# Up-projection of the FFN: one more block pair on the seven-product scheme, its weight sums formed by accumulating DMAs in a tile held in the idle residual space, and retuned split and generator timing

A Trainium2 kernel in Tile, reviewed for correctness before it was run.

## The reference

~~~python
import math
import jax, jax.numpy as jnp
from jax import lax
import numpy as np
D_MODEL = 2048
BATCH = 1
SEQ = 256
DEPTH = 2
GRID_W = 64
N_MIXERS = 2
HEAD_DIM = 128
A_HEADS = 16
A_KV_HEADS = 4
ROPE_THETA = 10000.0
A_Q_BLOCK = 128
A_QKV_WIDTH = (A_HEADS + 2 * A_KV_HEADS) * HEAD_DIM
B_GROUPS = ((128, 1), (512, 4), (2048, 16))
B_HEADS_PER_GROUP = 8
B_Q_BLOCK = 64
B_WIDTH = len(B_GROUPS) * B_HEADS_PER_GROUP * HEAD_DIM
B_QKV_WIDTH = 3 * B_WIDTH
REL_BUCKETS = 32
REL_MAX_DISTANCE = 1024
D_FF = 5632
CONV_WIDTH = 3
EPS = 1e-6
NEG_INF = -1e30
N_A_LAYERS = (DEPTH + 1) // 2
N_B_LAYERS = DEPTH // 2
kernel_name = "hybrid_axial_gqa_dilated_convffn_encoder"
def rms_norm(x, gain):
    xf = x.astype(jnp.float32)
    y = xf * lax.rsqrt(jnp.mean(xf * xf, axis=-1, keepdims=True) + EPS) * gain.astype(jnp.float32)
    return y.astype(x.dtype)
def axial_rope(x):
    seq = x.shape[1]
    rows = seq // GRID_W
    row_ids = jnp.repeat(jnp.arange(rows, dtype=jnp.float32), GRID_W)
    col_ids = jnp.tile(jnp.arange(GRID_W, dtype=jnp.float32), rows)
    half = HEAD_DIM // 2
    quarter = half // 2
    inv_freq = ROPE_THETA ** (-jnp.arange(quarter, dtype=jnp.float32) / quarter)
    def rot(xs, pos):
        ang = pos[:, None] * inv_freq[None, :]
        cos = jnp.cos(ang)[None, :, None, :]
        sin = jnp.sin(ang)[None, :, None, :]
        x1, x2 = xs[..., :quarter], xs[..., quarter:]
        return jnp.concatenate([x1 * cos - x2 * sin, x2 * cos + x1 * sin], axis=-1)
    return jnp.concatenate([rot(x[..., :half], row_ids), rot(x[..., half:], col_ids)], axis=-1)
def mixer_a(h, w_qkv, w_o, q_gain, k_gain):
    b, s, _ = h.shape
    qkv = h @ w_qkv
    nq = A_HEADS * HEAD_DIM
    nk = A_KV_HEADS * HEAD_DIM
    q = qkv[..., :nq].reshape(b, s, A_HEADS, HEAD_DIM)
    k = qkv[..., nq:nq + nk].reshape(b, s, A_KV_HEADS, HEAD_DIM)
    v = qkv[..., nq + nk:].reshape(b, s, A_KV_HEADS, HEAD_DIM)
    q = axial_rope(rms_norm(q.astype(jnp.float32), q_gain)).astype(h.dtype)
    k = axial_rope(rms_norm(k.astype(jnp.float32), k_gain)).astype(h.dtype)
    grp = A_HEADS // A_KV_HEADS
    nblk = s // A_Q_BLOCK
    qb = q.reshape(b, nblk, A_Q_BLOCK, A_KV_HEADS, grp, HEAD_DIM).transpose(1, 0, 2, 3, 4, 5)
    scale = HEAD_DIM ** -0.5
    def attend(q_blk):
        logits = jnp.einsum('bqkgd,bskd->bkgqs', q_blk, k).astype(jnp.float32) * scale
        p = jax.nn.softmax(logits, axis=-1).astype(v.dtype)
        return jnp.einsum('bkgqs,bskd->bqkgd', p, v)
    o = lax.map(attend, qb)
    o = o.transpose(1, 0, 2, 3, 4, 5).reshape(b, s, nq)
    return o @ w_o
def t5_bucket(rel):
    nb = REL_BUCKETS // 2
    max_exact = nb // 2
    base = jnp.where(rel > 0, nb, 0)
    n = jnp.abs(rel)
    nf = jnp.maximum(n, 1).astype(jnp.float32)
    large = max_exact + (jnp.log(nf / max_exact) / math.log(REL_MAX_DISTANCE / max_exact)
                         * (nb - max_exact)).astype(jnp.int32)
    large = jnp.minimum(large, nb - 1)
    return base + jnp.where(n < max_exact, n, large)
def dilated_group(q, k, v, rel_bias_g, window, dilation):
    b, s, h, d = q.shape
    half_span = window // (2 * dilation)
    L = s // dilation
    nblk = -(-L // B_Q_BLOCK)
    Lp = nblk * B_Q_BLOCK
    kv_len = B_Q_BLOCK + 2 * half_span
    qs = q.reshape(b, L, dilation, h, d)
    ks = k.reshape(b, L, dilation, h, d)
    vs = v.reshape(b, L, dilation, h, d)
    qs = jnp.pad(qs, ((0, 0), (0, Lp - L), (0, 0), (0, 0), (0, 0)))
    pad_kv = ((0, 0), (half_span, Lp - L + half_span), (0, 0), (0, 0), (0, 0))
    ks = jnp.pad(ks, pad_kv)
    vs = jnp.pad(vs, pad_kv)
    blk_start = jnp.arange(nblk) * B_Q_BLOCK
    key_idx = blk_start[:, None] + jnp.arange(kv_len)[None, :]
    kb = ks[:, key_idx]
    vb = vs[:, key_idx]
    qb = qs.reshape(b, nblk, B_Q_BLOCK, dilation, h, d)
    rel = jnp.arange(kv_len)[None, :] - half_span - jnp.arange(B_Q_BLOCK)[:, None]
    bias = rel_bias_g[t5_bucket(rel * dilation)].astype(jnp.float32).transpose(2, 0, 1)
    key_pos = key_idx - half_span
    valid = (jnp.abs(rel) <= half_span)[None] & ((key_pos >= 0) & (key_pos < L))[:, None, :]
    scale = d ** -0.5
    logits = jnp.einsum('bnqchd,bnkchd->bnchqk', qb, kb).astype(jnp.float32) * scale + bias[None, None, None]
    logits = jnp.where(valid[None, :, None, None], logits, NEG_INF)
    m = jnp.max(logits, axis=-1, keepdims=True)
    p = jnp.exp(logits - m)
    l = jnp.sum(p, axis=-1, keepdims=True)
    o = jnp.einsum('bnchqk,bnkchd->bnqchd', p.astype(v.dtype), vb).astype(jnp.float32)
    l_t = l[..., 0].transpose(0, 1, 4, 2, 3)
    o = o / l_t[..., None]
    log_z = (m[..., 0] + jnp.log(l[..., 0])).transpose(0, 1, 4, 2, 3)
    o = o.reshape(b, Lp, dilation, h, d)[:, :L].reshape(b, s, h, d)
    log_z = log_z.reshape(b, Lp, dilation, h)[:, :L].reshape(b, s, h)
    return o, log_z
def mixer_b(h, w_qkv, w_o, rel_bias):
    b, s, _ = h.shape
    n_g = len(B_GROUPS)
    hg = B_HEADS_PER_GROUP
    qkv = (h @ w_qkv).reshape(b, s, n_g, 3, hg, HEAD_DIM)
    outs, log_zs = [], []
    for g, (window, dil) in enumerate(B_GROUPS):
        o, lz = dilated_group(qkv[:, :, g, 0], qkv[:, :, g, 1], qkv[:, :, g, 2],
                              rel_bias[:, g * hg:(g + 1) * hg], window, dil)
        outs.append(o)
        log_zs.append(lz)
    wts = jax.nn.softmax(jnp.stack(log_zs, axis=0), axis=0)
    y = jnp.concatenate([wts[g][..., None] * outs[g] for g in range(n_g)], axis=2)
    y = y.reshape(b, s, B_WIDTH).astype(h.dtype)
    return y @ w_o
def conv_ffn(h, w_up, conv_w, conv_b, w_down):
    u = h @ w_up
    c = u.shape[-1]
    pad = CONV_WIDTH // 2
    u = lax.conv_general_dilated(u, conv_w[:, None, :].astype(u.dtype), window_strides=(1,),
                                 padding=((pad, pad),), dimension_numbers=('NWC', 'WIO', 'NWC'),
                                 feature_group_count=c) + conv_b
    gate, val = jnp.split(u, 2, axis=-1)
    return (jax.nn.silu(gate) * val) @ w_down
def setup_inputs(seed: int = 0) -> dict:
    key = jax.random.key(seed)
    ks = jax.random.split(key, 16)
    f32 = jnp.float32
    nrm = lambda k, shape, sc: jax.random.normal(k, shape, f32) * sc
    return {
        "x": jax.random.normal(ks[0], (BATCH, SEQ, D_MODEL), f32),
        "a_w_qkv": nrm(ks[1], (N_A_LAYERS, D_MODEL, A_QKV_WIDTH), D_MODEL ** -0.5),
        "a_w_o": nrm(ks[2], (N_A_LAYERS, A_HEADS * HEAD_DIM, D_MODEL), (A_HEADS * HEAD_DIM) ** -0.5),
        "a_q_gain": 1.0 + nrm(ks[3], (N_A_LAYERS, HEAD_DIM), 0.02),
        "a_k_gain": 1.0 + nrm(ks[4], (N_A_LAYERS, HEAD_DIM), 0.02),
        "b_w_qkv": nrm(ks[5], (N_B_LAYERS, D_MODEL, B_QKV_WIDTH), D_MODEL ** -0.5),
        "b_w_o": nrm(ks[6], (N_B_LAYERS, B_WIDTH, D_MODEL), B_WIDTH ** -0.5),
        "rel_bias": nrm(ks[7], (REL_BUCKETS, len(B_GROUPS) * B_HEADS_PER_GROUP), 0.5),
        "mix_norm": 1.0 + nrm(ks[8], (DEPTH, D_MODEL), 0.02),
        "ffn_norm": 1.0 + nrm(ks[9], (DEPTH, D_MODEL), 0.02),
        "w_up": nrm(ks[10], (DEPTH, D_MODEL, 2 * D_FF), D_MODEL ** -0.5),
        "conv_w": nrm(ks[11], (DEPTH, CONV_WIDTH, 2 * D_FF), CONV_WIDTH ** -0.5),
        "conv_b": nrm(ks[12], (DEPTH, 2 * D_FF), 0.01),
        "w_down": nrm(ks[13], (DEPTH, D_FF, D_MODEL), D_FF ** -0.5),
        "final_norm": 1.0 + nrm(ks[14], (D_MODEL,), 0.02),
    }
def reference(x, a_w_qkv, a_w_o, a_q_gain, a_k_gain, b_w_qkv, b_w_o, rel_bias,
              mix_norm, ffn_norm, w_up, conv_w, conv_b, w_down, final_norm):
    h = x
    for i in range(DEPTH):
        hn = rms_norm(h, mix_norm[i])
        j = i // N_MIXERS
        if i % N_MIXERS == 0:
            h = h + mixer_a(hn, a_w_qkv[j], a_w_o[j], a_q_gain[j], a_k_gain[j])
        else:
            h = h + mixer_b(hn, b_w_qkv[j], b_w_o[j], rel_bias)
        h = h + conv_ffn(rms_norm(h, ffn_norm[i]), w_up[i], conv_w[i], conv_b[i], w_down[i])
    return rms_norm(h, final_norm)
_drawn_inputs = setup_inputs
def setup_inputs(seed=0):
    import zlib
    import numpy as np
    out = dict(_drawn_inputs(seed))
    spreads = {}
    factors = {'a_q_gain': 8.0,
     'a_k_gain': 8.0,
     'mix_norm': 8.0,
     'conv_b': 5.507,
     'final_norm': 21.625,
     'ffn_norm': 4.929,
     'rel_bias': 3.565}
    for name, (base, spread) in spreads.items():
        noise = np.random.default_rng([zlib.crc32(name.encode()), seed]).standard_normal(out[name].shape)
        drawn = base * np.exp(spread * noise) if base else spread * noise
        out[name] = __import__('jax').numpy.asarray(drawn.astype(out[name].dtype))
    for name, factor in factors.items():
        out[name] = (out[name] * factor).astype(out[name].dtype)
    return out
~~~

## The kernel before

This version passed the check below.

Parts that the change does not touch are left out, as marked.

~~~python
from contextlib import ExitStack
from functools import partial
import concourse.bass as bass
import concourse.tile as tile
from concourse import mybir
from concourse._compat import with_exitstack
F32 = mybir.dt.float32
F32R = mybir.dt.float32r
AF = mybir.ActivationFunctionType
ALU = mybir.AluOpType
AX = mybir.AxisListType
P = 128
D = 2048
NT = 256
NKT = D // P
EPS = 1e-6
NPAIR = 11
NROW = 32 * NPAIR
HALVES = ((0, 6), (6, 11))
SCALE = 128.0 ** -0.5
NRAW, NHL = 4, 4
AHEAD = 60
UP = 2, 4, 6, 8
MIX = (0, 1), (0, 2), (1, 1), (1, 2)
MIX_ORDER = (1, 0), (2, 0), (3, 0), (1, 1), (2, 1), (0, None), (3, 1)
EVEN = range(0, 16, 2)
UP_ORDER = (1, 0), (2, 0), (3, 0), (0, None), (1, 1), (2, 1), (3, 1)
NWARM = 11
QC = [(q, c) for q in range(4) for c in range(4)]
BY_POOL, BY_ACT, BY_DVE = QC[:7], QC[7:13], QC[13:]
@with_exitstack
def tile_encoder(ctx: ExitStack, tc: tile.TileContext, x, xT, w_a, w_ao, q_gain, k_gain, w_b, w_bo,
                 rel_bias, gains, w_up, conv, w_down, final_norm, rope, ident_c, onehot, out):
    nc = tc.nc
    PS = bass.MemoryType.PSUM
    cpool = ctx.enter_context(tc.tile_pool(name="cpool", bufs=1))
    hpool = ctx.enter_context(tc.tile_pool(name="hpool", bufs=1))
    spool = ctx.enter_context(tc.tile_pool(name="spool", bufs=1))
    small = ctx.enter_context(tc.tile_pool(name="small", bufs=2))
    accp = ctx.enter_context(tc.tile_pool(name="accp", bufs=4, space=PS))
    psp = ctx.enter_context(tc.tile_pool(name="psp", bufs=4, space=PS))
    dpool = ctx.enter_context(tc.tile_pool(name="dpool", bufs=1, space=bass.MemoryType.DRAM))
    ident = cpool.tile([P, P], F32, name="ident")
    gain = cpool.tile([P, 4, NKT], F32, name="gain")
    nhalf = cpool.tile([P, 8], F32, name="nhalf")
    act0 = cpool.tile([P, 8], F32, name="act0")
    nc.gpsimd.memset(nhalf, -0.5)
    nc.scalar.dma_start(gain, gains)
    nc.scalar.activation(act0, nhalf, AF.Copy)
    nc.gpsimd.dma_start(ident, ident_c)
    h = {}
    small.tile([P, 8], F32, name="space", bufs=1)
# ... lines 53 to 56 left out
    def h_cols(c0, c1):
        i = c0 // 1024
        if i not in h:
            h[i] = hpool.tile([P, 2, 1024], F32, tag=f"h{i}", name=nm("h"))
        return h[i][:, :, c0 % 1024:(c1 - 1) % 1024 + 1]
    def h_of(n):
        return h_cols(n * 512, (n + 1) * 512)
    away = [dpool.tile([P, 2, 1024], F32, name=f"away{i}") for i in range(2)]
    more, splits = [False], [0]
    def put_away(i):
        nc.gpsimd.dma_start(away[i], h.pop(i))
    def fetch(i):
        nc.gpsimd.dma_start(h_cols(1024 * i, 1024 * i + 1024), away[i])
    def new_split():
        splits[0] += 1
        if more[0] and splits[0] % 3 == 0:
            t = hpool.tile([P, 4, 512], F32R, tag=f"h{splits[0] // 3 % 2}", name=nm("w"))
            return t[:, :2], t[:, 2:]
        return [spool.tile([P, 2, 512], F32R, tag=t, name=nm(t), bufs=NHL) for t in ("wh", "wl")]
    def ps_tile():
        return psp.tile([P, 512], F32, tag="ps", name=nm("ps"))
    turn = [0]
    def copy(o, i):
        turn[0] ^= 1
        if turn[0]:
            nc.scalar.activation(o, i, AF.Copy)
        else:
            nc.vector.tensor_copy(o, i)
    pending, spare, beside = [], [], []
    def start(gen):
        if next(gen, StopIteration) is not StopIteration:
            pending.append(gen)
    def step(mid=False):
        if mid:
            beside[:] = [g for g in beside if next(g, StopIteration) is not StopIteration]
            return
        while pending:
            if next(pending[0], StopIteration) is not StopIteration:
                return
            pending.pop(0)
        if spare and next(spare[0], StopIteration) is StopIteration:
            spare.pop(0)
    def drain(keep=0):
# ... lines 100 to 104 left out
    def raw_tile():
        count[0] += 1
        if extra[0] and count[0] % 3 == 0:
            pool, tags = extra[0]
            tags.append(tags.pop(0))
            return pool.tile([P, 2, 512], F32, tag=tags[0], name=nm("raw"), bufs=2 if len(tags) == 1 else 1)
        return spool.tile([P, 2, 512], F32, tag="raw", name=nm("raw"), bufs=NRAW)
    newest, evac = [None], [None]
    def of_m(x, m):
        return x[m] if isinstance(x, tuple) else x[:, m * P:(m + 1) * P]
    def feed(accs, lhs, kg, wap, first, last, by_m=False, pieces=1, mid=None, begun=()):
        raws, w = [], 2048 // pieces
        for i in range(max(pieces, 2)):
            if pieces < 4 or i % 2 == 0:
                raws.append(raw_tile())
            w = min(w, 1024)
            r = raws[-1].rearrange("p a c -> p (a c)")
            k = i % 2 if pieces == 4 else 0
            nc.sync.dma_start(r[:, k * w:(k + 1) * w], wap[:, i * w:(i + 1) * w])
            if mid is not None:
                mid(i)
        def mms(order):
            for m, kt in order:
                (wh, wl), j = hls[kt // 2], kt % 2
                xh, xl = lhs[4 * kg + kt][:2]
                st, sp = first and kt == 0 and m not in begun, last and kt == 3
                xh, xl = of_m(xh, m), of_m(xl, m)
                nc.tensor.matmul(accs[m], xh, wh[:, j, :], start=st, stop=False)
                nc.tensor.matmul(accs[m], xh, wl[:, j, :], start=False, stop=False)
                nc.tensor.matmul(accs[m], xl, wh[:, j, :], start=False, stop=sp)
        hls = []
        for s in range(2):
            wh, wl = new_split()
            r = raws[s]
            with tc.high_priority(offset=AHEAD):
                for i in range(max(pieces // 2, 1)):
                    c = slice(i, i + 1) if pieces == 4 else slice(0, 2)
                    nc.scalar.activation(wh[:, c], r[:, c], AF.Copy)
                    newest[0] = nc.vector.tensor_tensor(wl[:, c], r[:, c], wh[:, c].bitcast(F32), ALU.subtract)
            hls.append((wh, wl))
            if not by_m:
                for kt in (2 * s, 2 * s + 1):
# ... lines 147 to 150 left out
    def new_acc():
        return [accp.tile([P, 512], F32, tag="acc", name=nm("acc")) for _ in range(2)]
    def project(w, n, lhs, kgs, by_m=False):
        accs = new_acc()
        for i, kg in enumerate(kgs):
            end = i == len(kgs) - 1
            feed(accs, lhs, kg, w[n, kg], i == 0, end, by_m and end)
        return accs
    def fast_unit(acc, pick, wap0, wap1, begun, end, spot):
        def load(wap, i):
            r = raw_tile()
            nc.sync.dma_start(r.rearrange("p a c -> p (a c)"), wap[:, i * 1024:(i + 1) * 1024])
            return r
        b11, b21, b22, b12 = load(wap0, 0), load(wap0, 1), load(wap1, 1), load(wap1, 0)
        t1, t2, t4 = (b11, b22, b21) if spot is None else (spot(i) for i in range(3))
        sums = {3: (t1, b11, b12), 5: (b12, b12, b22), 7: (t2, t1, b22), 6: (t4, t2, b21)}
        for i, (q, r) in enumerate(((1, b11), (2, b21), (3, b22), (5, t1), (7, b12), (6, t2), (4, t4))):
            wh, wl = new_split()
            with tc.high_priority(offset=AHEAD):
                if q in sums:
                    nc.vector.tensor_tensor(*sums[q], ALU.add)
                nc.scalar.activation(wh, r, AF.Copy)
                newest[0] = nc.vector.tensor_tensor(wl, r, wh.bitcast(F32), ALU.subtract)
            xh, xl = pick[q]
            for j in range(2):
                st = q not in begun and j == 0
                sp = q in end and j == 1
                a, b = (x[j] if isinstance(x, tuple) else x[:, j] for x in (xh, xl))
                nc.tensor.matmul(acc[q], a, wh[:, j], start=st, stop=False)
                nc.tensor.matmul(acc[q], a, wl[:, j], start=False, stop=False)
                nc.tensor.matmul(acc[q], b, wh[:, j], start=False, stop=sp)
            begun.add(q)
            if spot is not None:
                step(i % 2 == 0)
    def fold(acc, n0, n1, one, two):
        def hs(m, n):
            return h_of(n)[:, m]
        tt = nc.vector.tensor_tensor
        a, v, w, c = one[:, 0], one[:, 1], two[:, 0], two[:, 1]
        nc.scalar.activation(a, acc[1], AF.Copy)
        yield
        tt(v, acc[6], a, ALU.subtract)
        tt(w, acc[7], v, ALU.add)
        yield
        tt(c, acc[5], v, ALU.add)
        tt(v, acc[5], w, ALU.add)
        yield
        tt(hs(0, n0), hs(0, n0), a, ALU.add)
        tt(hs(1, n0), hs(1, n0), w, ALU.subtract)
        yield
        tt(hs(0, n1), hs(0, n1), c, ALU.add)
        tt(hs(1, n1), hs(1, n1), v, ALU.add)
    def fold_away(acc, side, one, two):
        tt = nc.vector.tensor_tensor
        a, w, c, v = one[:, 0], one[:, 1], two[:, 0], two[:, 1]
        if side == 0:
            nc.scalar.activation(a, acc[1], AF.Copy)
            tt(v, acc[6], a, ALU.subtract)
            tt(w, acc[7], v, ALU.add)
            tt(c, acc[5], v, ALU.add)
            tt(v, acc[5], w, ALU.add)
            tt(a, acc[2], a, ALU.add)
            tt(w, acc[4], w, ALU.subtract)
        else:
            tt(c, acc[3], c, ALU.add)
            tt(v, acc[8], v, ALU.add)
    def pair(wd, ns, lhs, order, spot, folds, post, hurry=0, ready=None):
        (a2, a4), (a3, a8) = new_acc(), new_acc()
        acc, begun = {2: a2, 3: a3, 4: a4, 8: a8}, set()
        sides = [a2, a4], [a3, a8]
        fasts = [kg for kg, side in order if side is None]
        added, done = [], []
        def finish(side):
            added.append(side)
            if post is not None:
                return add_residual(sides[side], ns[side])
            if side == 0:
                done[:] = folds()
            fold_away(acc, side, *done)
            c = ns[side] * 512
            nc.gpsimd.dma_start(away[c // 1024][:, :, c % 1024:c % 1024 + 512], done[side], accum_op=ALU.add)
        def closing():
            yield from fold(acc, *ns, *folds())
            for side in range(2 if post else 0):
                yield
                while side not in added:
                    yield
                post(ns[side])
        for i, (kg, side) in enumerate(order):
            while ready is not None and kg not in ready:
                step()
            if i == 1 and post is not None and 1 not in h:
# ... lines 243 to 270 left out
    def project_last(w, n, lhs, kgs, first_done, last_done):
# ... lines 272 to 275 left out
        for kg in kgs[-2:]:
            hls = []
            for i in range(2):
                raw = raw_tile()
                wh, wl = (spool.tile([P, 2, 512], F32R, tag=t, name=nm(t), bufs=NHL) for t in ("wh", "wl"))
# ... lines 281 to 303 left out
        last_done(accs[1], parts)
    def project2(w, n0, n1, lhs, kgs, late, first_done, hook=None, cuts=(), drained=()):
        a0, a1 = new_acc(), new_acc()
        cuts = (0, *cuts, len(kgs) - late, len(kgs))
# ... lines 308 to 344 left out
    def pair_tile(pool, shape, tag, bufs=1, whole=False):
        if whole:
            return pool.tile(shape, F32, tag=tag + "h", name=nm(tag), bufs=bufs), None
        return tuple(pool.tile(shape, F32R, tag=tag + c, name=nm(tag + c), bufs=bufs) for c in "hl")
    def new_hT(kt):
        t = hpool.tile([P, 2 * NT], F32R, tag=f"x{kt}", name=nm("xh"))
        return t[:, :NT], t[:, NT:], t
    def pair_slot(kt, shape, dt=F32, name="pr"):
        return hpool.tile(shape, dt, tag=f"a{kt // 2}", name=nm(name))
    def new_slots(kts):
# ... lines 355 to 359 left out
        return slots
    def sumsq_cols(ss, n, junk):
        for m in range(2):
            nc.scalar.activation(junk(), h_of(n)[:, m], AF.Square,
                                 accum_out=ss[:, m, n:n + 1])
    def quad_tile(pool, tag, bufs=1):
        return pool.tile([P, 4, 8, 32], F32, tag=tag, name=nm("quad"), bufs=bufs)
    def wide_tile(pool, tag, bufs=1):
        return pool.tile([P, 8, P], F32, tag=tag, name=nm("wide"), bufs=bufs)
# ... lines 369 to 379 left out
    def quad_place(o, quad, which, pool):
        for i in which:
# ... lines 382 to 385 left out
            else:
                nc.scalar.activation(dst, src, AF.Copy)
    def late_transpose(hT, n, g, pool, tag, new_quad):
        def put(kt, src):
            hT[kt] = new_hT(kt)
# ... lines 391 to 424 left out
    def rsqrt_mean(dst, ss, n, eps=EPS):
        w = ss.shape[-1]
        ms = small.tile([P, w], F32, tag="ms", name=nm("ms"))
        nc.vector.tensor_scalar(ms, ss, 1.0 / n, eps, op0=ALU.mult, op1=ALU.add)
        nc.gpsimd.tensor_tensor(dst, ms, nhalf[:, :w], ALU.pow)
    warm = spool.tile([P, 2, 512], F32R, tag="wl", name="warm", bufs=NHL)
# ... lines 431 to 434 left out
    def finish_rstd(ss):
        tot = small.tile([P, 2], F32, tag="tot", name=nm("tot"))
        nc.vector.tensor_reduce(tot, ss, axis=AX.X, op=ALU.add)
        rstd = small.tile([P, 2], F32, tag="rstd", name=nm("rstd"))
# ... lines 439 to 444 left out
    def new_ss():
        return small.tile([P, 2, 4], F32, tag="ss", name=nm("ss"))
    def junk_of(pool):
        return lambda: pool.tile([P, 512], F32, tag="junk", name=nm("junk"))
    def load_taps(l):
        cr = spool.tile([P, 3, P], F32, tag="cr", name=nm("cr"), bufs=1)
        cw = spool.tile([P, NROW], F32, tag="cw", name=nm("cw"), bufs=1)
# ... lines 452 to 454 left out
        def turn():
            yield
            t = ps_tile()
            for a in range(3):
                w = min(P, NROW - a * P)
                nc.tensor.transpose(t[:, a * P:a * P + w], cr[:w, a, :], ident[:w, :w])
            nc.vector.tensor_copy(cw, t[:, :NROW])
        return cw, turn()
    def evac_scaled(pool, accs, rstd, bufs=2):
        o = pool.tile([P, 2, 512], F32, tag="stg", name=nm("stg"), bufs=bufs)
        for m in range(2):
            evac[0] = nc.scalar.activation(o[:, m, :], accs[m], AF.Copy, scale=rstd[:, m:m + 1])
        return o
    def sums_begun(lhs, kg, r, st, wait=0):
        for _ in range(wait):
            yield
        for j in range(4):
            hi, lo = lhs[4 * kg + j][:2]
            with tc.issue_after(newest[0].ins):
                nc.vector.tensor_tensor(r[:, j], hi.bitcast(F32), lo.bitcast(F32), ALU.add)
            if j == 1:
                yield
        v = r.rearrange("p (b j) (m t) -> p b j m t", b=2, m=2)
        st = st.rearrange("p i (j t) -> p i j t", j=2)
        a11, a21, a12, a22 = v[:, 0, :, 0], v[:, 0, :, 1], v[:, 1, :, 0], v[:, 1, :, 1]
        yield
        for o, x, y in ((0, a21, a22), (2, a21, a11), (1, a11, st[:, 0]), (3, a12, st[:, 1])):
            nc.vector.tensor_tensor(st[:, o], x, y, ALU.subtract)
        yield
    def sums_made(lhs, kg, at, st, picks):
        own = [pair_slot(at + 2 * i, [P, 4, 2, P], F32R, "s") for i in range(2)]
        split_in_order(*own, st.rearrange("p i (j t) -> p i j t", j=2))
        pick = {q: tuple(tuple(lhs[4 * kg + b + j][i][:, m * P:(m + 1) * P] for j in range(2)) for i in range(2))
                for q, b, m in ((1, 0, 0), (2, 2, 0), (4, 2, 1))}
        for q, i in ((5, 0), (6, 1), (7, 2), (3, 3)):
            pick[q] = own[0][:, i], own[1][:, i]
        picks[kg] = pick
    def sums(lhs, kg, at, r, st, picks):
        yield from sums_begun(lhs, kg, r, st)
        sums_made(lhs, kg, at, st, picks)
    def up_pair(w, ns, lhs, order, picks, junk, fold_tile, first_done):
        (a2, a4), (a3, a8) = new_acc(), new_acc()
        acc, begun = {2: a2, 3: a3, 4: a4, 8: a8}, set()
        sides = (a2, a4), (a3, a8)
        tt = nc.vector.tensor_tensor
        for i, (kg, side) in enumerate(order):
            later = {s for _, s in order[i + 1:]}
            if side is None:
                acc.update({q: ps_tile() for q in (1, 5, 6, 7)})
                end = [q for q, s in ((1, None), (5, None), (6, None), (7, None), (2, 0), (4, 0), (3, 1))
                       if not later & {None, s}]
                fast_unit(acc, picks[kg], w[ns[0], kg], w[ns[1], kg], begun, end, None)
            else:
                mine = ((2, 4), (3, 8))[side]
                feed(sides[side], lhs, kg, w[ns[side], kg], not begun.issuperset(mine),
                     not later & {side, None}, begun=[m for m in range(2) if mine[m] in begun])
                begun.update(mine)
            if 0 in begun or not begun >= {1, 2} or later & {0, None}:
                continue
            begun.add(0)
            a, t = junk(), fold_tile()
            v, w_ = t[:, 0], t[:, 1]
            nc.scalar.activation(a, acc[1], AF.Copy)
            with tc.issue_after(newest[0].ins):
                tt(v, acc[6], a, ALU.subtract)
                tt(w_, acc[7], v, ALU.add)
                tt(a2, a2, a, ALU.add)
                tt(a4, a4, w_, ALU.subtract)
            first_done((a2, a4))
            tt(v, acc[5], v, ALU.add)
            tt(w_, acc[5], w_, ALU.add)
# ... lines 526 to 528 left out
    def ffn(l, hT, ss_in, cw, g_next, last, side=None):
        with tc.tile_pool(name=nm("fpool"), bufs=1) as fp:
            junk = junk_of(fp)
            next_space[0] = fp, ("quad", 2), ("cv", 1)
            quad_tile(fp, "quad", 2)
            wide_tile(fp, "cv")
            fp.tile([P, 6, 2, P], F32R, tag="sx", name=nm("sx"), bufs=2)
# ... lines 536 to 538 left out
            part = small.tile([P, 2], F32, tag="part", name=nm("part"), bufs=1)
# ... lines 540 to 543 left out
            def load_fin():
                for n in range(4):
                    fins.append(hpool.tile([P, 512], F32, tag=f"x{n}", name=nm("fin")))
# ... lines 547 to 550 left out
            def u_tile(i):
                return fp.tile([P, 4 * 2 * 129], F32, tag=f"u{i}", name=nm("u"))
# ... lines 553 to 555 left out
            def folds():
                return [fp.tile([P, 2, 512], F32, tag=t, name=nm("fold")) for t in ("stg", "st")]
            def st_tile():
                return fp.tile([P, 2, 512], F32, tag="st", name=nm("fold"))
# ... lines 560 to 565 left out
            def conv(blk):
# ... lines 567 to 573 left out
                for j in range(4):
# ... lines 575 to 578 left out
                    if j == 1:
                        yield
            def turned(s, u, at_once=False):
                quad = quad_tile(fp, "quad", 2)
                for m in range(2):
# ... lines 584 to 594 left out
            def gate_gen(accs, blk, value):
# ... lines 596 to 598 left out
                if value is not None:
# ... lines 600 to 603 left out
                    yield from product(value)
            def product(value):
                n, u, cv, cg, _, _ = value
                yield from conv((n, u, cv))
                nc.vector.tensor_tensor(cv, cg, cv, ALU.mult)
            def value_gen(accs, blk, gate, last):
# ... lines 610 to 619 left out
                yield from turned(s, blk[1])
                wait = 5 if last is None or gate[0] + 1 in UP else 4 if gate[0] in UP else 2
                if gate[0] + 1 in UP and last is not None and last[5] // 4 in fast:
                    for _ in range(wait):
# ... lines 624 to 651 left out
            def combined(cv, k0):
                v = cv.rearrange("p (b j) (m t) -> p b j m t", b=2, m=2)
                st = fp.tile([P, 4, 2, P], F32, tag="quad", name=nm("st"), bufs=2)
                a11, a21, a12, a22 = v[:, 0, :, 0], v[:, 0, :, 1], v[:, 1, :, 0], v[:, 1, :, 1]
                for o, x, y in ((0, a21, a22), (2, a21, a11), (1, a11, st[:, 0]), (3, a12, st[:, 1])):
                    nc.vector.tensor_tensor(st[:, o], x, y, ALU.subtract)
                own = [pair_slot(k0 + 2 * i, [P, 4, 2, P], F32R, "s") for i in range(2)]
                sx = fp.tile([P, 6, 2, P], F32R, tag="sx", name=nm("sx"), bufs=2)
                hA, lA, hB, lB = sx[:, 0:2], sx[:, 2:4], sx[:, 4], sx[:, 5]
                split_in_order(*own, st)
                split_in_order(hA, lA, v[:, :, :, 0])
                split_in_order(hB, lB, a22)
                pick = {1: (hA[:, 0], lA[:, 0]), 2: (hA[:, 1], lA[:, 1]), 4: (hB, lB)}
                for q, i in ((5, 0), (6, 1), (7, 2), (3, 3)):
                    pick[q] = own[0][:, i], own[1][:, i]
                return pick, v, sx
            def plain_too(k0, spot, v, sx):
                c = pair_slot(spot, [P, 2, 2, P], F32R, "c")
# ... lines 670 to 674 left out
            def flush(value):
                yield
                yield from product(value)
                ready.add("u")
                yield
                yield
                yield from act_split(value)
            def next_u():
                us.append(us.pop(0))
                return us[0]
            picks = {}
            kgs = list(range(4))
            ready = set()
            for hf, (p0, p1) in enumerate(HALVES):
# ... lines 689 to 693 left out
                for p in range(p0, p1):
                    k0 = 4 * (p - p0)
                    cg = fp.tile([P, 4, NT], F32, tag="cg", name=nm("cg"))
                    cv = fp.tile([P, 4, NT], F32, tag="cv", name=nm("cv"))
                    gate, value = (p, next_u(), cg), (NPAIR + p, next_u(), cv, cg, slots, k0)
                    def gate_done(accs, gate=gate, last_value=last_value):
                        gen = gate_gen(accs, gate, last_value)
                        if gate[0] in UP:
                            next(gen)
                            beside.append(gen)
                        else:
                            start(gen)
                    first = partial(sums, hT, 0, 16, cg, cv, picks)
                    if p == p0 and hf == 1:
                        sums_made(hT, 0, 16, early[1], picks)
                    if p == 0:
                        va = project2(w_up[l], 0, NPAIR, hT, kgs, 1, gate_done, None, (), [first])
                    elif p in UP:
                        va = up_pair(w_up[l], (p, NPAIR + p), hT, UP_ORDER, picks, junk, st_tile, gate_done)
                    else:
                        gate_done(project(w_up[l], p, hT, kgs))
                        va = project(w_up[l], NPAIR + p, hT, kgs)
                    extra[0] = fp, ["raw2"]
                    more[0] = True
                    start(value_gen(va, value, gate, last_value))
                    last_value = value
                    if p == 1 and side is not None:
                        spare.append(side())
                more[0] = False
                start(flush(last_value))
                def post(n):
                    if hf == 1 and last:
                        for m in range(2):
                            hs = h_of(n)[:, m]
                            nc.scalar.activation(junk(), hs, AF.Square, accum_out=ss[:, m, n:n + 1])
                            nc.gpsimd.tensor_tensor(hs, hs, fin(n * 512, (n + 1) * 512), ALU.mult)
                        if n == 2:
                            nc.vector.tensor_reduce(part, ss[:, :, :3], axis=AX.X, op=ALU.add)
                            nc.vector.tensor_scalar(part, part, 1.0 / D, EPS, op0=ALU.mult, op1=ALU.add)
                    elif hf == 1:
                        sumsq_cols(ss, n, junk)
                        start(late_transpose(hTn, n, g_next, fp, "cg", lambda: quad_tile(fp, "quad", 2)))
                def done(accs, n):
                    add_residual(accs, n)
                    post(n)
                def square_into(hs, sc):
                    nc.vector.scalar_tensor_tensor(junk()[:, :hs.shape[-1]], hs, 1.0, hs, ALU.mult, ALU.mult,
                                                   accum_out=sc)
                def root(sc, base):
                    ms = small.tile([P, 1], F32, tag="ms", name=nm("ms"))
                    nc.vector.tensor_scalar(ms, sc, 1.0 / D, base, op0=ALU.mult, op1=ALU.add)
                    r = small.tile([P, 1], F32, tag="rstd", name=nm("rstd"))
# ... lines 746 to 748 left out
                def put(m, c0, c1, how, r):
# ... lines 750 to 752 left out
                    elif how == "act":
                        nc.scalar.activation(hs, hs, AF.Copy, scale=r)
                    else:
                        nc.vector.tensor_scalar(hs, hs, r, None, op0=ALU.mult)
                def send(m, c0, c1, eng):
                    eng.dma_start(outv[m, :, c0:c1], h_cols(c0, c1)[:, m])
                def first_out(acc):
# ... lines 760 to 765 left out
                    put(0, 1024, 1536, "act", r)
                    send(0, 0, 1024, nc.sync)
                    send(0, 1024, 2048, nc.sync)
                def last_out(acc, parts):
                    hs = h_of(3)[:, 1]
                    nc.vector.tensor_tensor(hs, acc, hs, ALU.add)
                    s2 = small.tile([P, 2], F32, tag="s2", name=nm("s2"), bufs=1)
# ... lines 773 to 775 left out
                    base = small.tile([P, 1], F32, tag="base", name=nm("base"), bufs=1)
# ... lines 777 to 796 left out
                if hf == 0:
                    for ns in (0, 1), (2, 3):
                        if ns[0] == 2:
                            early = [fp.tile([P, 4, NT], F32, tag=t, name=nm(t)) for t in ("cg", "cv")]
# ... lines 801 to 828 left out
        return hTn, ss
    def out_proj(w, slots, kgs, late, g_next, junk, pool, tag, new_quad, cuts=(), units=None):
        hTn, ss = {}, new_ss()
        def post(n):
# ... lines 833 to 894 left out
    def heads_T_dve(o, s, pool, tag):
        hi, lo = o
        t = hi if lo is None else pool.tile([P, 4, NT], F32, tag=tag, name=nm("tT"))
# ... lines 898 to 904 left out
    def mixer_a():
        with tc.tile_pool(name="apool", bufs=1) as ap:
# ... lines 907 to 909 left out
            rp = ap.tile([P, 2, 2, P], F32, tag="pTh", name="rp", bufs=4)
            gbs = ap.tile([P, 4, P], F32, tag="pTl", name="gbs", bufs=4)
            tabs = {}
            rstd = []
            def tables():
                nc.sync.dma_start(rp, rope)
                for i, (nme, g) in enumerate((("k", k_gain), ("q", q_gain))):
                    gb = gbs[:, i, :]
                    nc.sync.dma_start(gb, g.partition_broadcast(P))
                    ct = ap.tile([P, 2, P], F32, name="ct_" + nme)
                    st = ap.tile([P, 2, P], F32, name="st_" + nme)
# ... lines 921 to 928 left out
            def load_xT(n):
                xt = ap.tile([P, 4, NT], F32, tag=("qTh", "qTl", "vh", "vl")[n], name=nm("xt"))
# ... lines 931 to 965 left out
            def qk_post(accs, which, keep, scale=1.0, spread=False):
                s = evac_scaled(ap, accs, rstd[0], 1)
                ct, st = tabs[which]
                ssq = small.tile([P, 8], F32, tag="ssq", name=nm("ssq"))
                r = small.tile([P, 8], F32, tag="rqk", name=nm("rqk"), bufs=3)
                ro = ap.tile([P, 2, 512], F32, tag="ro", name=nm("ro"))
                t2 = ap.tile([P, 2, 512], F32, tag="t2", name=nm("t2"))
                sq = None if spread else pair_slot(16, [P, 2, 512], name="sq")
                for m in range(2):
                    if not spread:
                        nc.scalar.activation(sq[:, m, :], accs[m], AF.Square, scale=rstd[0][:, m:m + 1])
                    else:
                        for a in range(4):
                            nc.scalar.activation(junk()[:, :P], accs[m][:, a * P:(a + 1) * P], AF.Square,
                                                 scale=rstd[0][:, m:m + 1], accum_out=ssq[:, 4 * m + a:4 * m + a + 1])
                rv, sv = (t.rearrange("p m (a c) -> p m a c", a=4) for t in (ro, s))
                for m in range(2):
                    t5, s5 = (t[:, m, :].rearrange("p (a f e c) -> p a f e c", a=4, f=2, e=2) for t in (t2, s))
                    st5 = st[:, m, :].rearrange("p (f e c) -> p f e c", f=2, e=2)
                    for e in range(2):
                        nc.gpsimd.tensor_tensor(t5[:, :, :, e, :], s5[:, :, :, 1 - e, :],
# ... lines 987 to 989 left out
                yield
                with tc.high_priority(offset=AHEAD if which == "q" else 0):
                    nc.vector.tensor_tensor(ro, ro, t2, ALU.add)
                if not spread:
# ... lines 994 to 998 left out
            def k_gen(accs):
# ... lines 1000 to 1008 left out
                yield from heads_T_dve(kT, ro, ap, "t2")
            va = project2(w_a, 4, 5, hT, kgs, 1, lambda a: start(k_gen(a)), hook)
            v = evac_split(ap, va, rstd[0])
            cw, turn = load_taps(0)
            start(turn)
            def attend(g, accs):
                keep = []
                yield from qk_post(accs, "q", keep, SCALE, g > 0)
                ro, rq = keep
                rqv = rq.rearrange("p (m a) -> p m a", m=2)
                qT = pair_tile(ap, [P, 4, NT], "qT")
                yield
                beside.append(weigh(g, ro, rq, rqv, qT))
            def weigh(g, ro, rq, rqv, qT):
                prs = []
                for _ in heads_T(qT, ro):
                    pass
                for i in range(4):
                    yield
                    s = ps_tile()
                    for m in range(2):
                        mm3(s[:, m * NT:(m + 1) * NT], qT, kT,
                            (slice(None), i, slice(m * P, (m + 1) * P)), (slice(None), g), True, True)
                    mx = small.tile([P, 2], F32, tag="mx", name=nm("mx"), bufs=3)
                    nc.vector.tensor_reduce(mx, s.rearrange("p (m c) -> p m c", m=2), axis=AX.X,
                                            op=ALU.max, negate=True)
                    nc.vector.tensor_tensor(mx, mx, rqv[:, :, i], ALU.mult)
                    if i % 2 == 0:
                        both = pair_slot(4 * g + i, [P, 4, NT])
                    pr = both[:, i % 2 * 2:i % 2 * 2 + 2]
                    l = small.tile([P, 2], F32, tag="l", name=nm("l"), bufs=3)
                    for m in range(2):
                        nc.scalar.activation(pr[:, m, :], s[:, m * NT:(m + 1) * NT], AF.Exp,
# ... lines 1042 to 1044 left out
                    if (g, i) in ((3, 2), (3, 3)):
                        for m in range(2):
                            nc.scalar.activation(pr[:, m, :], pr[:, m, :], AF.Copy, scale=l[:, m:m + 1])
                    else:
                        nc.gpsimd.tensor_tensor(pr, pr, l[:, :, None].to_broadcast([P, 2, NT]), ALU.mult)
# ... lines 1050 to 1055 left out
            def times_v(g, i, pTs):
# ... lines 1057 to 1059 left out
                second = next(pTs)
                slots.update(new_slots((at, at + 1)))
                for j, pT in enumerate((first, second)):
                    yield
                    ot = ps_tile()[:, :NT]
                    o = ot.rearrange("p (m c) -> p m c", m=2)
                    pT = tuple(t.rearrange("p (m k) c -> p k m c", m=2) for t in pT)
                    for kt in range(2):
                        mm3(o, v, pT, (slice(None), kt, slice(g * P, (g + 1) * P)), (slice(None), kt), kt == 0, kt == 1)
# ... lines 1069 to 1077 left out
            def by_transfer(g, i, prs):
                quad = yield from turn_pair(i, prs)
                there = dpool.tile([P, 4, 256], F32, tag="there", name=nm("there"), bufs=3)
# ... lines 1081 to 1128 left out
    scr = dpool.tile([24, 1024], F32, name="scr")
    def bias_lines():
        oc, oh, ln = (pair_slot(kt, [P, 1024], dt, t) for kt, t, dt in ((22, "oc", F32), (20, "oh", F32R), (14, "ln", F32)))
        nc.gpsimd.dma_start(oc, onehot)
        rb = small.tile([P, 24], F32, name="rb", bufs=1)
# ... lines 1134 to 1137 left out
        rh, rl = (small.tile([P, 24], F32R, name=t, bufs=1) for t in ("rh", "rl"))
# ... lines 1139 to 1149 left out
    def mixer_b(hT, ss_in):
        with tc.tile_pool(name="bpool", bufs=1) as bp:
# ... lines 1152 to 1158 left out
            btg = bp.tile([P, 2, 4, P], F32, tag="btg", name="btg")
# ... lines 1160 to 1162 left out
            def biases(hf, g):
                if g == 0:
                    bt0 = [bp.tile([P, 2, 2, NT], F32, tag=f"e{n}", name=nm("bt0")) for n in range(2)]
# ... lines 1166 to 1177 left out
            def tmp():
                return bp.tile([P, 4, NT], F32, tag="pT", name=nm("tmp"), bufs=2)
            def fold_tile():
                return bp.tile([P, 2, 512], F32, tag="vh", name=nm("fold"))
            cw, turn = load_taps(1)
            allp = slice(None)
            for hf in range(2):
                nmx = small.tile([P, 3, 8], F32, tag="nmx", name=nm("nmx"))
                lsum = small.tile([P, 3, 8], F32, tag="lsum", name=nm("lsum"))
                nmv = nmx.rearrange("p g (m a) -> p g m a", m=2)
                probs = []
                e = small.tile([P, 3, 8], F32, tag="e", name=nm("e"))
                def heads(o, s):
                    hi, lo = o
                    t = hi if lo is None else bp.tile([P, 4, NT], F32, tag="vl", name=nm("tT"))
# ... lines 1193 to 1208 left out
                def s_gen(g, accs, kT, bts, nmx=nmx, lsum=lsum, nmv=nmv, probs=probs, e=e):
# ... lines 1210 to 1215 left out
                    W = NT if g == 0 else P
                    for i in range(4):
# ... lines 1218 to 1223 left out
                        lg = bp.tile([P, 2, NT], F32, tag="lg", name=nm("lg"), bufs=2)
# ... lines 1225 to 1245 left out
                    mn = small.tile([P, 8], F32, tag="mn", name=nm("mn"))
# ... lines 1247 to 1256 left out
                def value_stage(hf=hf, probs=probs, e=e, vs=vs):
# ... lines 1258 to 1286 left out
                    def round_head(i):
                        both = bp.tile([P, 2, 2 * NT], F32R, tag="pT", name=nm("pT"), bufs=2)
# ... lines 1289 to 1362 left out
                v12 = [bp.tile([P, 2, 512], F32, tag=f"e{n}", name=nm("v12")) for n in range(2)]
# ... lines 1364 to 1370 left out
            def spot(i):
                t = ("vh", 1) if i == 0 else ("pT", 2)
                return bp.tile([P, 2, 512], F32, tag=t[0], name=nm("sum"), bufs=t[1])
            def folds():
                return [bp.tile([P, 2, 512], F32, tag=t, name=nm("fold")) for t in ("btg", "vh")]
# ... lines 1376 to 1414 left out
def kernel(**inputs):
# ... lines 1416 to 1446 left out
    for name, v in ins:
        v = np.ascontiguousarray(v)
        arrays[f"in_{name}_dram"] = v
        args.append(nc.dram_tensor(f"in_{name}_dram", v.shape, mybir.dt.from_np(v.dtype), kind="ExternalInput").ap())
    args.append(nc.dram_tensor("out_0_dram", (NT, D), F32, kind="ExternalOutput").ap())
# ... lines 1452 to 1456 left out
~~~

## The change

The change puts block pair 1 on the seven-product up-projection as well. It moves half of that unit's weights into a `home` tile in the `h0` space, which is idle while the residual is in DRAM. Two of the four weight sums are formed by accumulating DMAs instead of VectorE adds, and the first product runs ahead of the plain feeds so that the accumulate into its operand has time to land. Extra hi/lo split tiles now come only from `h1`, every fifth split, and the last attention group in mixer A waits one more turn before its scores.

~~~diff
--- before.py
+++ after.py
@@ -19,9 +19,9 @@
 HALVES = ((0, 6), (6, 11))
 SCALE = 128.0 ** -0.5
 NRAW, NHL = 4, 4
 AHEAD = 60
-UP = 2, 4, 6, 8
+UP = 1, 2, 4, 6, 8
 MIX = (0, 1), (0, 2), (1, 1), (1, 2)
 MIX_ORDER = (1, 0), (2, 0), (3, 0), (1, 1), (2, 1), (0, None), (3, 1)
 EVEN = range(0, 16, 2)
 UP_ORDER = (1, 0), (2, 0), (3, 0), (0, None), (1, 1), (2, 1), (3, 1)
@@ -68,10 +68,10 @@
     def fetch(i):
         nc.gpsimd.dma_start(h_cols(1024 * i, 1024 * i + 1024), away[i])
     def new_split():
         splits[0] += 1
-        if more[0] and splits[0] % 3 == 0:
-            t = hpool.tile([P, 4, 512], F32R, tag=f"h{splits[0] // 3 % 2}", name=nm("w"))
+        if more[0] and splits[0] % 5 == 0:
+            t = hpool.tile([P, 4, 512], F32R, tag="h1", name=nm("w"))
             return t[:, :2], t[:, 2:]
         return [spool.tile([P, 2, 512], F32R, tag=t, name=nm(t), bufs=NHL) for t in ("wh", "wl")]
     def ps_tile():
         return psp.tile([P, 512], F32, tag="ps", name=nm("ps"))
@@ -181,8 +181,46 @@
                 nc.tensor.matmul(acc[q], b, wh[:, j], start=False, stop=sp)
             begun.add(q)
             if spot is not None:
                 step(i % 2 == 0)
+    def home_unit(acc, pick, wap0, wap1, begun, home):
+        def flat(x):
+            return x.rearrange("p a c -> p (a c)")
+        def product(q, r, end=()):
+            wh, wl = new_split()
+            with tc.high_priority(offset=AHEAD):
+                nc.scalar.activation(wh, r, AF.Copy)
+                newest[0] = nc.vector.tensor_tensor(wl, r, wh.bitcast(F32), ALU.subtract)
+            xh, xl = pick[q]
+            for j in range(2):
+                st, sp = q not in begun and j == 0, q in end and j == 1
+                a, b = (x[j] if isinstance(x, tuple) else x[:, j] for x in (xh, xl))
+                nc.tensor.matmul(acc[q], a, wh[:, j], start=st, stop=False)
+                nc.tensor.matmul(acc[q], a, wl[:, j], start=False, stop=False)
+                nc.tensor.matmul(acc[q], b, wh[:, j], start=False, stop=sp)
+            begun.add(q)
+        def total(o, x, y):
+            with tc.high_priority(offset=AHEAD):
+                nc.vector.tensor_tensor(o, x, y, ALU.add)
+        t1, b12 = home[:, :2], home[:, 2:]
+        nc.sync.dma_start(flat(t1), wap0[:, :1024])
+        nc.sync.dma_start(flat(b12), wap1[:, :1024])
+        nc.gpsimd.dma_start(flat(b12), wap1[:, 1024:], accum_op=ALU.add)
+        product(1, t1, (1,))
+        nc.gpsimd.dma_start(flat(t1), wap1[:, :1024], accum_op=ALU.add)
+        def rest(end):
+            b21, b22 = raw_tile(), raw_tile()
+            nc.sync.dma_start(flat(b21), wap0[:, 1024:])
+            nc.sync.dma_start(flat(b22), wap1[:, 1024:])
+            product(2, b21, end)
+            product(3, b22, end)
+            total(b22, t1, b22)
+            product(5, t1, end)
+            product(7, b12, end)
+            total(b21, b22, b21)
+            product(6, b22, end)
+            product(4, b21, end)
+        return rest
     def fold(acc, n0, n1, one, two):
         def hs(m, n):
             return h_of(n)[:, m]
         tt = nc.vector.tensor_tensor
@@ -491,20 +529,26 @@
         picks[kg] = pick
     def sums(lhs, kg, at, r, st, picks):
         yield from sums_begun(lhs, kg, r, st)
         sums_made(lhs, kg, at, st, picks)
-    def up_pair(w, ns, lhs, order, picks, junk, fold_tile, first_done):
+    def up_pair(w, ns, lhs, order, picks, junk, fold_tile, first_done, home=None):
         (a2, a4), (a3, a8) = new_acc(), new_acc()
         acc, begun = {2: a2, 3: a3, 4: a4, 8: a8}, set()
+        if home is not None:
+            acc[1] = ps_tile()
+            rest = home_unit(acc, picks[0], w[ns[0], 0], w[ns[1], 0], begun, home)
         sides = (a2, a4), (a3, a8)
         tt = nc.vector.tensor_tensor
         for i, (kg, side) in enumerate(order):
             later = {s for _, s in order[i + 1:]}
             if side is None:
-                acc.update({q: ps_tile() for q in (1, 5, 6, 7)})
+                acc.update({q: ps_tile() for q in (1, 5, 6, 7) if q not in acc})
                 end = [q for q, s in ((1, None), (5, None), (6, None), (7, None), (2, 0), (4, 0), (3, 1))
                        if not later & {None, s}]
-                fast_unit(acc, picks[kg], w[ns[0], kg], w[ns[1], kg], begun, end, None)
+                if home is not None:
+                    rest(end)
+                else:
+                    fast_unit(acc, picks[kg], w[ns[0], kg], w[ns[1], kg], begun, end, None)
             else:
                 mine = ((2, 4), (3, 8))[side]
                 feed(sides[side], lhs, kg, w[ns[side], kg], not begun.issuperset(mine),
                      not later & {side, None}, begun=[m for m in range(2) if mine[m] in begun])
@@ -708,9 +752,10 @@
                         sums_made(hT, 0, 16, early[1], picks)
                     if p == 0:
                         va = project2(w_up[l], 0, NPAIR, hT, kgs, 1, gate_done, None, (), [first])
                     elif p in UP:
-                        va = up_pair(w_up[l], (p, NPAIR + p), hT, UP_ORDER, picks, junk, st_tile, gate_done)
+                        va = up_pair(w_up[l], (p, NPAIR + p), hT, UP_ORDER, picks, junk, st_tile, gate_done,
+                                     hpool.tile([P, 4, 512], F32, tag="h0", name=nm("home")))
                     else:
                         gate_done(project(w_up[l], p, hT, kgs))
                         va = project(w_up[l], NPAIR + p, hT, kgs)
                     extra[0] = fp, ["raw2"]
@@ -1022,8 +1067,10 @@
             def weigh(g, ro, rq, rqv, qT):
                 prs = []
                 for _ in heads_T(qT, ro):
                     pass
+                if g == 3:
+                    yield
                 for i in range(4):
                     yield
                     s = ps_tile()
                     for m in range(2):
~~~

## The check

The check is the build for the chip, then a run in the instruction-level simulator with its race detector on. The run must end, and the outputs must be finite and agree with the reference within bounds. The ways it can end:

A. it passes
B. a data race: two accesses to the same memory (SBUF, PSUM or DRAM) that nothing orders, a PSUM bank conflict among them
C. a semaphore race: a wait that different increments can meet, or an increment or clear that is not ordered with a wait and can change what the wait sees
D. deadlock or hang: instructions wait on each other for ever, whether the build finds the cycle, the simulator stops, or the run times out
E. NaN or inf turns up in an output or on the way
F. wrong values: finite, but they differ from the reference by more than the check allows
G. a read of memory that was never written or still holds another tile's data, or an access out of bounds
H. the build refuses the kernel: no space, an operand or instruction that the hardware rules do not allow, or a check of the builder such as low-precision accumulation
I. the chip stops the program with an error

## The review, before the run

**Algebra.** The old unit formed `t1=b11+b12`, `b12+=b22`, `t2=t1+b22`, `t4=t2+b21`. The new one makes the first two by DMA and the last two by `total(b22, t1, b22)` and `total(b21, b22, b21)`. Product 3 reads `b22` and product 2 reads `b21` before they are overwritten. Product 1 reads plain `b11` before the accumulate into `t1`. The operands and sums are the same as before, so numerics should not move beyond one more pair using the scheme.

**Ordering on `home`.**
- The sync DMA writes `b12`, then the gpsimd accumulate rewrites the same bytes. This is a write-after-write on a tracked tile, so Tile makes Pool wait for the first DMA.
- ScalarE and VectorE read `t1` in `product(1, t1, (1,))`, then the accumulate writes it. This is a tracked write-after-read.
- `product(5, t1, end)`, `product(7, b12, end)` and the first `total` are tracked reads after the DMAs.
- Accumulation is issued from gpsimd in F32 with no cast. The Trainium skill's DMA page ties accumulation to SWDGE and discusses accumulating into SBUF. Each run is 1024 elements. `finish` in `pair` already uses the same call with a DRAM destination.

**PSUM.** `accp` and `psp` use 4+4 banks. `acc[1]` is now held across three feeds, leaving three `ps` slots for the generators. Products 5, 6 and 7 then take those three, and `if q not in acc` prevents a second tile for 1. The release of `acc[1]` needs only product 1 and the Copy into `junk()`, so no cycle appears there.

**Flags.** `begun` gains 1 early. `st` is true only for its first matmul, and `end=(1,)` closes the group. The fold still waits, because `later & {0, None}` is non-empty until `(0, None)` is done. Products 2 and 4 continue groups begun by the feeds; product 3 starts its own.

**Slots.** `home` is 8 KiB, the size of `h0` already. `new_split` no longer touches `h0`, which is essential: a split there would wait for `home` while `home`'s own later splits queue behind it in `wh`/`wl`. `put_away` must precede pair 1; the old code already took `h0` for splits from then on. Before pair 6, the half-0 down projection accumulates into `away` and does not need `h[0]`. `rest` needs only two raw tiles instead of four.

**`picks[0]` timing.** It is now read at the start of pair 1, immediately after `project2`. `sums` needs its first `next` and three more. If `drained` starts it before the late feeds of both accumulators, and each feed gives two ordinary steps, that makes four, which is enough. The step lines and the body of `project2` are hidden. For pair 6, `sums_made` runs first.

**Generators.** Pairs 1 and 2 are now consecutive fast pairs.
- `gate_gen(1)` moves to `beside`. An up pair gives six feeds instead of eight, about four fewer ordinary steps, but a whole gate generator leaves the `pending` queue, so backlog should not grow.
- `product(value 0)` falls several mid steps after `first_done`. `value_gen(0)` should have turned its values by then, and `wait` is already 5 for `last is None`.
- The extra yield in `weigh` shifts emission by one turn, and the later drain should absorb it.

**Least trusted.** Pair 6 runs with whatever `extra[0]` the down projection left, since it is reset to `raw2` only after the pair. If that list named `h0`, a feed's raw tile would wait for `home`. `home`'s release would wait for products 5 and 7, whose `wh` tiles come after that feed's `wh` tile. That would be a slot deadlock at build. The raw tile is 4 KiB and `h0` is 8 KiB, and no visible line pairs `hpool` with `extra`, so this looks unlikely.

Chances: A 0.65, B 0.05, C 0.01, D 0.12, E 0.01, F 0.05, G 0.03, H 0.07, I 0.01.

Forecast: A

## The result

The version passed the check. It also gave the right result on a Trainium2 chip.

## Which parts matter

Each of these was run through the same check:

- the change without its part at lines 23 to 23 (from `UP = 2, 4, 6, 8`) of the kernel before: passed the check
- the change without its part at lines 72 to 73 (from `if more[0] and splits[0] % 3 == 0:`) of the kernel before: deadlocked ("DeadlockException: Deadlock detected! / Tile w_699_3486 (needed by I-3487, InstActivation from kernel.py::142) is waiting for a slot of tag 'h0' of pool 'hpool' (bufs=1); all of that tag's slots are held by home_679_3377. / Tile w_726_3622 (needed by I-3623, InstActivation from kernel.py::142) is waiting for a slot of tag 'h1' of pool 'hpool' (bufs=1); all of that tag's slots are held by w_711_3546.")

## Why

**The slot of `h0` decides.** `home` is first written by its DMA at the start of `up_pair`, and it is still needed in `rest(end)`: `product(5, t1, end)`, `total(b22, t1, b22)` and `product(7, b12, end)` read it. `UP_ORDER` places three `feed` calls, `(1, 0), (2, 0), (3, 0)`, between the two. Each `feed` takes two splits, so at least six splits lie inside `home`'s life, besides those of `home_unit` itself.

The old rule, `splits[0] % 3 == 0` with tag `f"h{splits[0] // 3 % 2}"`, sends every sixth split to `h0`. Six consecutive splits always contain one. Wherever `more[0]` is on, as in pairs 1, 2, 4 and 8, a feed's split would ask for the slot that `home` holds.

The run without the new rule shows this. In code order `home_679_3377` comes first and `w_699_3486` later; line 142 is the feed's `nc.scalar.activation(wh[:, c], r[:, c], AF.Copy)`. The waiter is `w_699_3486`, for `h0`, held by `home_679_3377`.

The way back to the holder is read from the code. The old rule takes `h1` three splits after `h0`. The tile numbers from `w_699_3486` to `w_711_3546` fit the second split of feed `(2, 0)`, the two splits of feed `(3, 0)`, and then the split of `product(2, b21, end)` as `w_711_3546`. The next split on `h0`, six after `w_699_3486`, is then that of `product(7, b12, end)`. It reads `home` but can take its slot only after `w_699_3486`, so `home` is never read out. The message names no wait for `wh` or `wl`. The second wait fits this as a consequence: product 2 accumulates into `a2` behind the stuck feed, so `w_711_3546` keeps `h1`, and `w_726_3622`, by the same count the first split of feed `(1, 1)`, waits for it.

With `splits[0] % 5 == 0` and `tag="h1"`, no split touches `h0`. While the residual is in DRAM, a split waiting for `h1` waits for an earlier split, whose matmuls come earlier.

**Accumulates into `home`.** `nc.gpsimd.dma_start(flat(b12), wap1[:, 1024:], accum_op=ALU.add)` rewrites bytes of the preceding sync DMA, and Tile makes the second wait for the first. `product(1, t1, (1,))` reads plain `b11` before the accumulate into `t1` is traced. Swapping those two lines would give product 1 `b11 + b12` (not run).

**Sums in place.** Products 2 and 3 split `b21` and `b22` before `total` overwrites them. A `total` moved above its product would corrupt that term (not run).

**Product 1 started early.** `acc[1]` is allocated before the feeds, and `if q not in acc` keeps `update` from replacing it with an empty bank. Without that test the fold would read a bank that product 1 never wrote (not run). `end=(1,)` closes the group at once.

**`picks[0]` for pair 1.** It is filled by the `sums` generator passed to `project2` as `drained`. The lookup happens while the program is built, so an absent entry would have stopped the build. The pass shows that it was there.

**What is not settled.** The run with `UP = 2, 4, 6, 8` also passed, so pair 1 is not what the rest depends on. The extra `yield` in `weigh` and the single lines of `home_unit` were not run apart. The step counts of the generators depend partly on lines left out above. The runs do not tell whether the new split period of 5 matters, apart from the move off `h0`.

## On a chip

This version also gave the right result on a Trainium2 chip. What a simulator pass alone would leave open is the accumulating DMA into SBUF: the Trainium skill's page on DMA states that, on the chip, another DMA's write landing between the accumulate's read and its own write is lost, so the result rests on the waits that Tile places around the two accumulates into `home`. Nothing shown says whether the simulator models that window.

## The review in hindsight

The forecast was right. The deciding step was the slot argument: "`new_split` no longer touches `h0`, which is essential: a split there would wait for `home` while `home`'s own later splits queue behind it in `wh`/`wl`." The run without that part deadlocked on this very tag, with `home_679_3377` as the holder. The message lists no wait for `wh` or `wl`, so that half of the argument is not shown by the run; there the split of product 7, which reads `home`, queues on `h0` itself.

The step could have been made firm with a count. Three feeds of two splits each give six splits, and the old rule sends one split in six to `h0`, so the collision was certain in any up pair with `more[0]` on.

The doubt over `extra[0]` in pair 6 was a different route to the same kind of deadlock. It depended on lines left out, and the pass closes it. The estimate of "about four fewer ordinary steps" rests on step lines that are left out, and no run tests it apart.

## What to carry to other kernels

When a change parks a long-lived tile in a slot that other code borrows in rotation, list every borrower of that tag and count how many borrowings fall between the tile's first write and its last read. If the tag has one slot, even one borrowing falls inside, and the last read has to wait for that borrower, the build deadlocks, as the run with the old rotation did. When sums are formed in place, by accumulating DMA or by vector add, check that each plain use of the operand is placed before the add that overwrites it, and that the add waits for those uses and for any earlier DMA into the same bytes.
